# A change to a kernel

A Trainium2 kernel in raw Bass. Each change is traced through the code before it is run; then its result is given, and at the end why.

## The inputs

From the reference program:

~~~python
D_MODEL = 1024
BATCH = 1
SEQ = 512
DEPTH = 2
N_MIXERS = 2
N_RWKV_LAYERS = (DEPTH + 1) // 2
N_ATTN_LAYERS = DEPTH // 2
RWKV_HEAD_SIZE = 64
RWKV_HEADS = D_MODEL // RWKV_HEAD_SIZE
RWKV_DECAY_LORA = max(32, int(round(1.8 * D_MODEL ** 0.5 / 32)) * 32)
RWKV_AAA_LORA = max(32, int(round(1.8 * D_MODEL ** 0.5 / 32)) * 32)
RWKV_MV_LORA = max(32, int(round(1.3 * D_MODEL ** 0.5 / 32)) * 32)
RWKV_GATE_LORA = max(32, int(round(0.6 * D_MODEL ** 0.8 / 32)) * 32)
RWKV_LN_EPS = 64e-5
ATTN_HEAD_DIM = 64
ATTN_HEADS = D_MODEL // ATTN_HEAD_DIM
DILATION_PAIRS = ((128, 1), (512, 4), (2048, 16))
N_GROUPS = len(DILATION_PAIRS)
BAND_BLOCK = max(w // d for w, d in DILATION_PAIRS)
NUM_BUCKETS = 32
MAX_DISTANCE = max(w for w, _ in DILATION_PAIRS)
NEG_INF = -1e30
D_FF = -(-8 * D_MODEL // (3 * 256)) * 256
RMS_EPS = 1e-6
kernel_name = "hybrid_rwkv7_dilated_attn_trunk"
~~~

The reference program's inputs, by name, type and shape:

~~~text
x: float32 [1, 512, 1024]
mix_norm: float32 [2, 1024]
ffn_norm: float32 [2, 1024]
ffn_w_in: float32 [2, 1024, 5632]
ffn_w_out: float32 [2, 2816, 1024]
rwkv_mu: float32 [1, 6, 1024]
rwkv_w_rkv: float32 [1, 3, 1024, 1024]
rwkv_w0: float32 [1, 1024]
rwkv_w1: float32 [1, 1024, 64]
rwkv_w2: float32 [1, 64, 1024]
rwkv_a0: float32 [1, 1024]
rwkv_a1: float32 [1, 1024, 64]
rwkv_a2: float32 [1, 64, 1024]
rwkv_v0: float32 [0, 1024]
rwkv_v1: float32 [0, 1024, 32]
rwkv_v2: float32 [0, 32, 1024]
rwkv_g1: float32 [1, 1024, 160]
rwkv_g2: float32 [1, 160, 1024]
rwkv_k_k: float32 [1, 1024]
rwkv_k_a: float32 [1, 1024]
rwkv_r_k: float32 [1, 1024]
rwkv_ln_w: float32 [1, 1024]
rwkv_ln_b: float32 [1, 1024]
rwkv_w_o: float32 [1, 1024, 1024]
attn_w_qkv: float32 [1, 1024, 9216]
attn_q_gain: float32 [1, 3, 64]
attn_k_gain: float32 [1, 3, 64]
attn_w_o: float32 [1, 1024, 1024]
rel_bias: float32 [32, 48]
~~~

## The kernel

This version passes the check below. Parts that the changes do not touch are left out, as marked.

~~~python
import math
from contextlib import ExitStack
import numpy as np
import concourse.bass as bass
from concourse import mybir
F32 = mybir.dt.float32
F32R = mybir.dt.float32r
ALU = mybir.AluOpType
ACT = mybir.ActivationFunctionType
P = 128
S = 512
D = 1024
KC = D // P
HD = 64
NHP = D // P
NT = S // P
CH = 64
NCH = S // CH
F = 2816
FC = F // P
# ... lines 21 to 24 left out
RAW = 2
PAN = 3
# ... lines 27 to 34 stand in the diff
PAN_WO1 = PAN_QKV + 9 * NHP
# ... lines 36 to 41 stand in the diff
N_LEV = 6
C_HALF = C_LEV + (N_LEV - 1) * CH
C_RESET = C_HALF + CH
C_OH = C_RESET + 512
N_CONST = C_OH + 3 * 384
def shape_constants():
# ... lines 48 to 54 left out
    row, col = (i % CH)[:, None], np.arange(CH)[None, :]
    c[:, C_SCORE:C_SCORE + CH] = -1.0 * (row < col)
    c[:, C_SCORE + CH:C_SCORE + P] = row <= col
    for e in range(2):
        flipped = (col % 2 == 1) & (row == col - 1)
        plain = (row % 2 == 1) & (col == row - 1)
# ... lines 61 to 68 left out
    for g in range(3):
# ... lines 70 to 80 left out
        at = C_OH + g * 384
# ... lines 82 to 89 left out
O_RAW = 0
O_WHI = O_RAW + RAW * 1024
O_WLO = O_WHI + PAN * 1024
O_CON = O_WLO + PAN * 1024
O_PV = O_CON + 512
N_PV = len(VECS) * KC + 6 + 5
O_SM = O_PV + 160
O_RSTD = O_SM + 96
O_X = O_RSTD + S
O_A = O_X + KC * S
O_B = O_A + 2 * KC * S
TOTAL = 53120
K_EPS, K_LNEPS, K_KKB, K_ONE, K_ZERO = range(len(VECS) * KC + 6, N_PV)
O_TW = O_B
O_TA = O_TW + S
O_TG = O_TA + S
O_C1 = O_TG + 2 * S
O_H = O_C1
# ... lines 108 to 117 stand in the diff
O_LWG = O_LWA + 2 * 2 * P
O_AR = O_LWG + 2 * 2 * P
O_BT = O_AR + 2 * 2 * S
O_KT = O_BT + 2 * S
O_BN = O_KT + 2 * S
# ... lines 123 to 127 left out
O_EM = O_EP + NCH * (CH + 1)
O_Q1 = O_EM + S
O_RN = O_Q1 + S
O_KK = O_RN + S
O_KS = O_KK + S
# ... lines 133 to 140 left out
O_PQ = O_XI + S
O_R2 = O_PQ + 2 * S
O_GT = O_R2 + S
# ... lines 144 to 149 stand in the diff
O_NT1 = O_A
O_FT = O_A + 6 * S
# ... lines 152 to 172 left out
def trunk(nc, xT, stream, lora_out, pvec, const, rel33, out):
    with ExitStack() as ctx:
# ... lines 175 to 188 left out
        banks = [ctx.enter_context(nc.psum_tensor(f"bank{i}", [P, 512], F32)) for i in range(8)]
        bias_rows = nc.dram_tensor("bias_rows", [3 * 16 * 384], F32, kind="Internal").ap()
# ... lines 191 to 196 left out
        def f(off, n=S, lo=0, hi=P):
            return window(as_f32, off, n, lo, hi)
        def r(off, n=S, lo=0, hi=P):
            return window(as_f32r, off, n, lo, hi)
        def rf(off, n=S, lo=0, hi=P):
            return r(off, n, lo, hi).bitcast(F32)
        def con(c, n=P, lo=0, hi=P):
            return f(O_CON + c, n, lo, hi)
        def vec(name, k, lo=0, hi=P):
            return f(O_PV + VECS.index(name) * KC + k, 1, lo, hi)
        def kol(c, lo=0, hi=P):
            return f(O_PV + c, 1, lo, hi)
        def xk(k):
            return f(O_X + k * S)
# ... lines 211 to 245 stand in the diff
        SIDE = {0: [("w", 1), ("kk", 1), ("b_tr", 0), ("bonus", 1), ("akv", 0), ("mean", -1), ("var", -1),
                    ("first", 1), ("bsc", 1), ("ksc", 1), ("g", -1)],
                1: [("a", 1), ("v_tr", 0), ("a_tr", 0), ("k_tr", 0), ("akv", 0), ("first", 1), ("bsc", 1), ("ksc", 1)]}
        SIDE_TURN = {b: {use: n for n, use in enumerate(each_iteration(SIDE[b]))} for b in SIDE}
        def side_read(eng, b, name, hp):
# ... lines 251 to 257 stand in the diff
        def flip_turn(hp, h, g):
# ... lines 259 to 274 left out
        def att_read(eng, b, name, hp):
# ... lines 276 to 283 stand in the diff
                return PAN_QKV + t - T_QKV
            return PAN_OUT1 + (FC * (t - T_OUT1 + 1) - 1) // 8
        def full(eng, t):
            eng.wait_ge(s["dense"], TILE_AT[t])
        def freed(t):
            return s[f"tile_free{t % 2}"]
        block = ctx.enter_context(nc.Block())
        @block.sync
        def _(sp):
            for k in range(KC):
                sp.dma_start(hk(k), xT[k * P:(k + 1) * P, :]).then_inc(s[f"x_in{k}"], 16)
# ... lines 295 to 310 stand in the diff
                    sp.wait_ge(s["a_ps"], hp - 1)
                sp.dma_start(f(O_LWA + hp % 2 * 2 * P, 2 * P).rearrange("p (l n) -> p l n", l=2),
                             lora_out[:, 0:2, hp * P:(hp + 1) * P]).then_inc(s[f"lwa_in{hp % 2}"], 16)
            def output_gate_weights(hp):
                if hp >= 2:
                    sp.wait_ge(s["g_ps"], hp - 1)
                sp.dma_start(f(O_LWG + hp % 2 * 2 * P, 2 * P).rearrange("p (l n) -> p l n", l=2),
                             lora_out[:, 2:4, hp * P:(hp + 1) * P]).then_inc(s[f"lwg_in{hp % 2}"], 16)
# ... lines 319 to 322 left out
            sp.wait_ge(s["bias_dma"], 48)
            for g in range(3):
                rows = bias_rows[g * 16 * 384:(g + 1) * 16 * 384]
                copies = bias_copies[g * 16 * P * 384:(g + 1) * 16 * P * 384]
# ... lines 327 to 339 stand in the diff
                panel(p)
                hp, i = divmod(p - PAN_QKV, 9)
                if 0 <= hp < NHP and i in (7, 8):
                    h = i - 7
                    if hp == 0 and h == 0:
                        sp.wait_ge(s["bias_rep"], 48)
# ... lines 346 to 359 left out
        def _(pe):
            def mm(out, lhsT, rhs, start=True, stop=True):
                return nc.tensor.matmul(out, lhsT, rhs, start=start, stop=stop, skip_group_check=True)
            def flip(out, in_):
                return nc.tensor.transpose(out, in_, con(C_ID))
            def product(t, q0, rhs_hi, rhs_lo, chunks, gate=None, gate0=0):
                if t >= 2:
                    pe.wait_ge(freed(t), t // 2)
# ... lines 368 to 379 stand in the diff
                    if col == 7 or j == chunks - 1:
                        last.then_inc(s["dense"], 1)
            def norm_sum(n):
                pe.wait_ge(s["sq_sum"], KC * (n + 1))
# ... lines 384 to 404 stand in the diff
            def half(off, e, n=CH):
                return f(off, n, CH * e, CH * (e + 1))
# ... lines 407 to 415 left out
            def key_norm_sum(hp):
                fill(0, "kk", hp)
                pe.wait_ge(s["kk_sq"], hp + 1)
                mm(banks[0][:, :], con(C_HEAD), f(O_Q1)).then_inc(s["kk_ps"], 1)
            def bonus_sum(hp):
                fill(0, "bonus", hp)
                pe.wait_ge(s["rk"], hp + 1)
# ... lines 423 to 430 stand in the diff
                pe.wait_ge(s["ar_a"], hp + 1)
# ... lines 432 to 582 left out
                last.then_inc(s["ry_ps"], 1)
# ... lines 584 to 590 stand in the diff
                    if hp:
                        pe.wait_ge(s["y_sb"], hp)
                else:
# ... lines 594 to 600 stand in the diff
                fill(0, "mean", hp)
                pe.wait_ge(s["y_sb"], hp + 1)
                mm(banks[0][:, :], con(C_MEAN), f(O_Y)).then_inc(s["mean_ps"], 1)
            def variance(hp):
                fill(0, "var", hp)
                pe.wait_ge(s["y_sq"], hp + 1)
                mm(banks[0][:, :], con(C_MEAN), f(O_Y)).then_inc(s["var_ps"], 1)
            def output_gate(hp):
# ... lines 609 to 611 left out
                mm(banks[0][:, :], f(lw, P), f(O_TG), True, False)
# ... lines 613 to 618 stand in the diff
                    gates(k + 1)
                if here:
                    off_diagonal(k, 1)
                if after:
# ... lines 623 to 650 stand in the diff
                    walk(k - 1, 6)
                if here:
# ... lines 653 to 684 stand in the diff
                for i in range(2 * FC):
                    product(t_in + i, 8 * (pan_in + i), lambda c: r(O_XG + c * S), lambda c: r(O_XG + (KC + c) * S),
# ... lines 687 to 709 left out
            def logits(hp, pair):
# ... lines 711 to 714 left out
                for e in range(2):
                    n = pair % 2 * 2 + e
                    for g in ((0,) if pair < 2 else (1, 2)):
                        first = P if pair < 2 and n == 0 else 0
# ... lines 719 to 797 left out
        def _(act):
            A = nc.scalar.activation
            ahead = [0]
# ... lines 801 to 861 stand in the diff
            def half(off, e, n=S):
                return f(off, n, CH * e, CH * (e + 1))
# ... lines 864 to 870 stand in the diff
                    act.wait_ge(s["bt"], hp)
                side(0, (s["w_ps"], hp + 1), f(O_SW), ACT.Sigmoid, bias=vec("w0", hp))
                side(1, (s["a_ps"], hp + 1), f(O_SA), ACT.Sigmoid, bias=vec("a0", hp))
            def key_norm(hp):
                side_read(act, 0, "kk", hp)
                A(f(O_RN), f(O_RN), ACT.Ln, scale=65536.0).then_inc(s["kk_ln"], 1)
# ... lines 877 to 935 left out
            def squares_of_centred(hp):
                side_read(act, 0, "mean", hp)
                A(f(O_Y), f(O_YC), ACT.Square).then_inc(s["y_sq"], 1)
            def deviation(hp):
                if hp:
                    act.wait_ge(s["fin"], hp)
# ... lines 942 to 950 stand in the diff
            for k in range(-1, NHP + 1):
                here, after, before = 0 <= k < NHP, k + 1 < NHP, k >= 1
# ... lines 953 to 958 stand in the diff
                    keep_inverse(k, 1)
                if after:
# ... lines 961 to 972 left out
                if here:
                    keep_a_k_v(k)
# ... lines 975 to 980 stand in the diff
                    deviation(k - 1)
                if here:
# ... lines 983 to 990 stand in the diff
# ... lines 991 to 993 left out
                    A(r(O_XG + m * S), f(base + i % 2 * S), ACT.Copy).then_inc(s["xg_hi"], 1)
# ... lines 995 to 1008 left out
            def free(ins, b):
                ins.then_inc(s[f"bank{b}_free"], 1)
# ... lines 1011 to 1030 left out
            def exps(hp, h, half):
                sm = O_SM + 40 * h
                act.wait_ge(s[f"neg_max{h}"], 2 * hp + half + 1)
                for n in range(4 * half, 4 * half + 4):
                    first = P if n == 0 else 0
# ... lines 1036 to 1091 left out
        def _(dve):
            V = nc.vector
# ... lines 1094 to 1104 stand in the diff
                if first:
                    V.tensor_copy(f(acc), f(sq)).then_inc(s["sq_sum"], 1)
                else:
                    dve.wait_ge(s["sq_sum"], i)
                    TT(f(acc), f(acc), f(sq), ALU.add).then_inc(s["sq_sum"], 1)
            for k in range(KC):
# ... lines 1111 to 1154 stand in the diff
                    mix_low(i)
            def free(ins, b):
                return ins.then_inc(s[f"bank{b}_free"], 1)
# ... lines 1158 to 1165 left out
            def key_norm(hp):
                dve.wait_ge(s["kk_ps"], hp + 1)
                free(TS(f(O_RN), banks[0][:, :], 1e-24, None, ALU.max), 0)
            def unit_key(hp):
# ... lines 1170 to 1176 stand in the diff
                STT(f(O_Q1), f(O_A + hp * S), vec("r_k", hp), f(O_KS), ALU.mult, ALU.mult).then_inc(s["rk"], 1)
            def scale_at(hp):
                return O_SM + (8, 16, 32)[hp % 3]
            def chunk_scales(hp):
                dve.wait_ge(s["ep"], hp + 1)
                TT(f(scale_at(hp), NCH - 1).rearrange("p (c o) -> p c o", o=1),
                   bc(f(O_EP + CH, NCH * (CH + 1) - CH), (CH + 1, NCH - 1), (1, 1)),
                   f(O_SM + 1, NCH - 1).rearrange("p (c o) -> p c o", o=1), ALU.mult).then_inc(s["scale"], 1)
            def bonus(hp):
# ... lines 1186 to 1192 stand in the diff
                    free(TT(bc(f(off + hp % 2 * 2 * S + h * S), (P, NT), (1, P)),
# ... lines 1194 to 1229 left out
            def readout(hp):
                dve.wait_ge(s["ry_ps"], hp + 1)
                for e in range(2):
# ... lines 1233 to 1235 left out
                    TT(bc(f(O_R2 + e * CH, S - e * CH), (P, NT), (1, CH)),
                       banks[4 + e][:, 0:4 * CH].rearrange("p (q i) -> p q i", q=NT),
                       bc(ar, (2 * P, NT), (1, CH)), ALU.add).then_inc(s["r2_sb"], 1)
            def walk(hp, c):
                dve.wait_ge(s["s_ps"], 6 * hp + c)
                STT(f(O_HB + c * P, P), banks[7][:, 0:P], f(scale_at(hp) + c, 1),
                    f(O_HB + c * P, P), ALU.mult, ALU.add).then_inc(s["s_sb"], 1)
# ... lines 1243 to 1259 stand in the diff
                .then_inc(s["one_ka"], 1)
            dve.wait_ge(s["zeroed"], 2)
            for k in range(-1, NHP + 1):
                here, after, before = 0 <= k < NHP, k + 1 < NHP, k >= 1
# ... lines 1264 to 1316 left out
                if after:
                    score_masks(k + 1, "bsc", O_BU)
# ... lines 1319 to 1324 stand in the diff
                def low(m):
# ... lines 1326 to 1425 left out
            def normalize(hp, h, half):
# ... lines 1427 to 1436 left out
                for n in range(4):
                    first = P if n == half == 0 else 0
# ... lines 1439 to 1484 left out
            for m in range(KC):
# ... lines 1486 to 1488 left out
                TT(xk(m), banks[t % 2][:, :], xk(m), ALU.add).then_inc(freed(t), 1)
        @block.gpsimd
# ... lines 1491 to 1499 stand in the diff
            pool.wait_ge(s["mask_in"], 16)
# ... lines 1501 to 1510 left out
            def gate_key(hp):
                side_read(pool, 1, "a", hp)
                if hp:
# ... lines 1514 to 1520 stand in the diff
                    pool.wait_ge(s["em"], hp)
# ... lines 1522 to 1552 left out
            def finish(hp):
# ... lines 1554 to 1556 left out
                TT(f(O_YC), f(O_YC), f(O_RS), ALU.mult).then_inc(s["y_step"], 1)
                pool.wait_ge(s["y_step"], 2 * hp + 1)
                TS(f(O_YC), f(O_YC), vec("ln_w", hp), vec("ln_b", hp), ALU.mult, ALU.add).then_inc(s["y_step"], 1)
                pool.wait_ge(s["y_step"], 2 * hp + 2)
# ... lines 1561 to 1567 stand in the diff
                    gate_key(k + 1)
# ... lines 1569 to 1573 left out
                    finish(k - 1)
# ... lines 1575 to 1582 stand in the diff
    a = {k: np.asarray(v) for k, v in inputs.items()}
    def tiles(w):
        k, m = w.shape
        return w.reshape(k // P, P, m // P, P).transpose(2, 0, 1, 3).reshape(-1, P, P)
    def padded(w, rows, cols):
        out = np.zeros((rows, cols), np.float32)
        out[:w.shape[0], :w.shape[1]] = w
        return out
# ... lines 1591 to 1598 stand in the diff
    g2 = a["rwkv_g2"][0]
# ... lines 1600 to 1606 left out
    at = len(vecs) * KC
    for g in range(3):
        pvec[:, at + g] = np.tile(a["attn_q_gain"][0, g], 2)
        pvec[:, at + 3 + g] = np.tile(a["attn_k_gain"][0, g], 2)
# ... lines 1611 to 1617 left out
    ins = [nc.dram_tensor(k, v.shape, mybir.dt.from_np(v.dtype), kind="ExternalInput").ap() for k, v in arrays.items()]
# ... lines 1619 to 1622 left out
~~~

## The check

Each version is built for the chip and then run in the instruction-level simulator with its race detector on. The run must end, and the outputs must be finite and agree with the reference within bounds. A version can fail by a data race, a semaphore race, a deadlock, NaN or inf, wrong values, a read of memory that it has not written, or a refusal by the build. The simulator fills memory that was never written with NaN and refuses most reads of bytes that still belong to an earlier tile. The race detector takes semaphore waits and drains, with what follows from them, as order. Queue order serves between TensorE's matmuls and transposes, except in the row-tile case below; on another engine it does not order a compute instruction's write after an earlier compute instruction's read, whatever the distance. It also counts as data races, when nothing orders them, two engines on one PSUM bank and 32-partition quadrant, reads included; two matmuls from different row tiles of one tiling mode into one bank and quadrant; and two Pool instructions in which different Q7 cores both read or both write the same 16 partitions, the cores being counted from each operand's start partition. A wait on an engine's compute instruction covers its earlier compute instructions. Most reads of SBUF or PSUM bytes last written under another tensor's name are refused, padding included.

## Change 1, to the kernel above

~~~diff
--- before.py
+++ after.py
@@ -27,8 +27,10 @@
 LEAD = PAN - 1
 VECS = ["mix0", "ffn0", "mix1", "ffn1", "mu0", "mu1", "mu2", "mu3", "mu4", "mu5",
         "w0", "a0", "k_k", "k_a", "r_k", "ln_w", "ln_b"]
-PAN_R, PAN_W, PAN_K, PAN_V, PAN_A, PAN_G = 0, 8, 9, 17, 25, 26
-PAN_WO0 = 28
+PAN_K, PAN_V, PAN_W, PAN_R, PAN_A, PAN_G = 0, 2, 3, 4, 12, 13
+PAN_PROJ = PAN_G + 2
+N_PROJ = 2 * NHP - 3
+PAN_WO0 = PAN_PROJ + N_PROJ
 PAN_IN0 = PAN_WO0 + KC
 PAN_OUT0 = PAN_IN0 + 2 * FC
 PAN_QKV = PAN_OUT0 + FC
@@ -36,6 +38,13 @@
 PAN_IN1 = PAN_WO1 + KC
 PAN_OUT1 = PAN_IN1 + 2 * FC
 N_PAN = PAN_OUT1 + FC
+N_SPLIT = N_PAN - PAN_R - N_PROJ
+def is_split(p):
+    return PAN_R <= p < PAN_PROJ or p >= PAN_WO0
+def split_of(p):
+    return p - PAN_R if p < PAN_PROJ else p - PAN_R - N_PROJ
+def panel_of(q):
+    return q + PAN_R if q < PAN_PROJ - PAN_R else q + PAN_R + N_PROJ
 C_ID, C_ONES, C_HEAD, C_MEAN = 0, 128, 256, 384
 C_SCORE, C_FIRST = 512, 640
 C_LEV = 768
@@ -108,10 +117,11 @@
 O_XX = O_H + (KC + 1) * S
 O_XM = O_XX + KC * S
 O_TMP = O_XM + 4 * KC * S
-O_OH = O_TMP + 4 * S
+N_TMP = 3
+O_OH = O_XM + 3 * KC * S
 O_REL = O_OH + 3 * 384
 O_E = O_REL + 48
-assert O_E + 384 <= TOTAL
+assert O_E + 3 * 384 <= O_TMP
 O_CM = O_C1
 N_CM = C_OH - C_SCORE
 O_LWA = O_CM + N_CM
@@ -144,6 +154,9 @@
 O_HB = O_GT + NCH * P
 O_Y = O_HB + NCH * P
 O_YC = O_Y + S
+O_KIN = O_YC + S
+O_VIN = O_KIN + 2 * S
+assert O_VIN + 2 * S <= TOTAL and O_TMP + N_TMP * S <= O_KIN
 O_RS = O_RSTD
 O_NT0 = O_BU
 assert O_YC + S <= TOTAL and O_NT0 >= O_B + 2 * KC * S
@@ -211,35 +224,43 @@
         def hk(k, shift=0):
             return f(O_H + k * (S + 1) + 1 - shift)
         NORM_SUM = banks[7]
-        MIX_ORDER = [0, 3, 1, 2, 4, 5]
-        MIX_END = [PAN_W, PAN_K, PAN_V, PAN_A, PAN_G, PAN_WO0]
-        MIX_HI = [O_XM, O_A + KC * S, O_XM + 2 * KC * S, O_XM, O_XM + 2 * KC * S, O_XX]
-        MIX_LO = [O_XM + KC * S, O_X, O_XM + 3 * KC * S, O_XM + KC * S, O_XM + 3 * KC * S, None]
+        O_MIXK, O_MIXV, O_MIXW = O_A + KC * S, O_X, O_XM + 2 * KC * S
+        MIX_ORDER = [0, 4, 5]
+        MIX_END = [PAN_A, PAN_G, PAN_PROJ]
+        MIX_HI = [O_XM, O_XM + 2 * KC * S, O_XX]
+        MIX_LO = [O_XM + KC * S, O_XM + 3 * KC * S, None]
         def mix_hi(j, k):
             return r(MIX_HI[j] + k * S)
         def mix_lo(j, k):
             return r(MIX_LO[j] + k * S) if MIX_LO[j] is not None else r(O_H + k * (S + 1) + 1)
-        MIXED_AT = {2: [8, 9, 10], 3: [11, 12, 13], 4: [14, 15], 5: [16, 17], 6: [18, 19], 7: [20, 21], 8: [22, 23],
-                    17: [32, 33], 18: [34, 35], 19: [36, 37], 20: [38, 39],
-                    21: [40, 41], 22: [42, 43], 23: [44, 45], 24: [46, 47]}
-        MIXED_AT.update({9 + n: [24 + n] for n in range(KC)})
+        MIXED_AT = {PAN_R + n: [KC + 3 * n + i for i in range(3) if 3 * n + i < 2 * KC] for n in range(6)}
         NORM_TMP = [O_NT0, O_NT1, O_NT1]
-        T_WO0, T_IN0 = PAN_WO0, PAN_WO0 + KC
+        def kin(hp):
+            return f(O_KIN + hp % 2 * S)
+        def vin(hp):
+            return O_VIN + hp % 2 * S
+        def proj_of_key(hp):
+            return 2 * hp - 3
+        def proj_of_value(hp):
+            return 2 * hp - 2
+        T_WO0 = PAN_PROJ
+        T_IN0 = T_WO0 + KC
         T_OUT0 = T_IN0 + 2 * FC
         T_QKV = T_OUT0 + KC
         T_WO1 = T_QKV + 9 * NHP
         T_IN1 = T_WO1 + KC
         T_OUT1 = T_IN1 + 2 * FC
         TILE_AT, PANEL_AT, steps = [], [], 0
-        for chunks, tiles in ((KC, T_OUT0), (FC, KC), (KC, T_OUT1 - T_QKV), (FC, KC)):
-            for n in range(chunks * tiles):
+        for chunks, tiles in ((KC, T_WO0), (KC, -N_PROJ), (KC, KC + 2 * FC), (FC, KC), (KC, T_OUT1 - T_QKV), (FC, KC)):
+            for n in range(chunks * abs(tiles)):
                 if n % 8 == 7 or n % chunks == chunks - 1:
                     steps += 1
                 if n % 8 == 7:
                     PANEL_AT.append(steps)
-                if n % chunks == chunks - 1:
+                if n % chunks == chunks - 1 and tiles > 0:
                     TILE_AT.append(steps)
         assert len(PANEL_AT) == N_PAN
+        YO_AT = {NHP - 2: [0, 1, 2], NHP - 1: [3, 4, 5], NHP: [6, 7]}
         def each_iteration(uses):
             return [(name, k + ahead) for k in range(-1, NHP + 1) for name, ahead in uses
                     if 0 <= k + ahead < NHP]
@@ -251,7 +272,7 @@
             eng.wait_ge(s[f"bank{b}_free"], SIDE_TURN[b][name, hp] + 1)
         def projected(eng):
             for b in range(2):
-                eng.wait_ge(s[f"tile_free{b}"], PAN_WO0 // 2)
+                eng.wait_ge(s[f"tile_free{b}"], (T_WO0 + 1 - b) // 2)
         GROUPS = [[("A", 0, 1), ("A", 1, 0), ("A", 1, 1), ("A", 2, 0)], [("A", 2, 1), ("A", 3, 0), ("A", 3, 1)],
                   [("B", 0, 0), ("B", 0, 1), ("B", 1, 0), ("B", 1, 1)],
                   [("B", 2, 0), ("B", 2, 1), ("B", 3, 0), ("B", 3, 1)]]
@@ -276,8 +297,10 @@
             eng.wait_ge(s[f"bank{b}_free"], att_turn(b, name, hp) + 1)
         NORM_ACC = [O_TMP + 2 * S] + [x + 5 * S for x in NORM_TMP]
         def p_of(t):
+            if t < T_WO0:
+                return t
             if t < T_OUT0:
-                return t
+                return t + N_PROJ
             if t < T_QKV:
                 return PAN_OUT0 + (FC * (t - T_OUT0 + 1) - 1) // 8
             if t < T_OUT1:
@@ -295,16 +318,18 @@
                 if k == 0:
                     sp.dma_start(f(O_CON, 512), const[:, 0:512]).then_inc(s["con_in"], 16)
                     sp.dma_start(f(O_PV, N_PV), pvec).then_inc(s["con_in"], 16)
-            def panel(p):
-                if p >= RAW:
-                    sp.wait_ge(s["w_lo"], p - RAW + 1)
-                sp.dma_start(f(O_RAW + p % RAW * 1024, 1024), stream[p]).then_inc(s[f"w_raw{p % RAW}"], 16)
-            for p in range(PAN_WO0 + RAW):
-                panel(p)
-                if p == 1:
+                if k == 3:
                     sp.dma_start(f(O_OH, 3 * 384, 0, 33), const[0:33, C_OH:C_OH + 3 * 384]).then_inc(s["oh_in"], 16)
                     sp.dma_start(f(O_REL, 48, 0, 33), rel33).then_inc(s["oh_in"], 16)
-            full(sp, PAN_WO0 - 1)
+            def panel(p):
+                if p >= RAW and is_split(p - RAW):
+                    sp.wait_ge(s["w_lo"], split_of(p - RAW) + 1)
+                elif p >= RAW:
+                    sp.wait_ge(s["dense"], PANEL_AT[p - RAW])
+                sp.dma_start(f(O_RAW + p % RAW * 1024, 1024), stream[p]).then_inc(s[f"w_raw{p % RAW}"], 16)
+            for p in range(PAN_PROJ + RAW):
+                panel(p)
+            full(sp, T_WO0 - 1)
             sp.dma_start(f(O_CM, N_CM), const[:, C_SCORE:C_OH]).then_inc(s["mask_in"], 16)
             def gate_weights(hp):
                 if hp >= 2:
@@ -327,13 +352,15 @@
                 sp.dma_start(copies.rearrange("(h i u) -> h i u", h=16, i=P),
                              bass.AP(tensor=rows.tensor, offset=g * 16 * 384, ap=[[384, 16], [0, P], [1, 384]]))\
                     .then_inc(s["bias_rep"], 16)
-            gate_weights(2)
-            for hp in range(2, NHP):
-                if hp + 1 < NHP:
-                    gate_weights(hp + 1)
-                output_gate_weights(hp)
-            side_read(sp, 0, "bonus", NHP - 1)
-            sp.wait_ge(s["v_tr"], NHP)
+            for k in range(-1, NHP - 1):
+                if k + 3 < NHP:
+                    gate_weights(k + 3)
+                for p in (PAN_PROJ + 2 * (k + 2), PAN_PROJ + 2 * (k + 2) + 1):
+                    if p < PAN_WO0 + RAW:
+                        panel(p)
+                if k >= 1:
+                    output_gate_weights(k + 1)
+            sp.wait_ge(s["dense"], PANEL_AT[PAN_PROJ + proj_of_value(NHP - 1)])
             for k in range(KC):
                 sp.dma_start(xk(k), xT[k * P:(k + 1) * P, :]).then_inc(s["x_again"], 16)
             for p in range(PAN_WO0 + RAW, N_PAN):
@@ -368,12 +395,13 @@
                 bank = banks[t % 2]
                 for j in range(chunks):
                     p, col = divmod(q0 + j, 8)
+                    q = split_of(p)
                     if j == 0 or col == 0:
-                        pe.wait_ge(s["w_lo"], p + 1)
+                        pe.wait_ge(s["w_lo"], q + 1)
                     if gate:
                         pe.wait_ge(s[gate], gate0 + j + 1)
-                    w_hi = r(O_WHI + p % PAN * 1024 + col * P, P)
-                    w_lo = r(O_WLO + p % PAN * 1024 + col * P, P)
+                    w_hi = r(O_WHI + q % PAN * 1024 + col * P, P)
+                    w_lo = r(O_WLO + q % PAN * 1024 + col * P, P)
                     mm(bank[:, :], w_hi, rhs_hi(j), j == 0, False)
                     mm(bank[:, :], w_hi, rhs_lo(j), False, False)
                     last = mm(bank[:, :], w_lo, rhs_hi(j), False, j == chunks - 1)
@@ -384,21 +412,46 @@
                 if n:
                     pe.wait_ge(s["ln_norm"], n)
                 mm(NORM_SUM[:, :], con(C_ONES), f(NORM_ACC[n])).then_inc(s["norm_ps"], 1)
+            pe.wait_ge(s["oh_in"], 32)
+            for g in range(3):
+                mm(banks[2 + g][0:16, 0:384], f(O_REL + 16 * g, 16, 0, 33),
+                   f(O_OH + 384 * g, 384, 0, 33)).then_inc(s["bias_ps"], 1)
             pe.wait_ge(s["con_in"], 32)
             norm_sum(0)
-            t = 0
-            for j in range(6):
+            def raw(p, c):
+                return f(O_RAW + p % RAW * 1024 + c * P, P)
+            def plain(t, mixed, gate):
+                if t >= 2:
+                    pe.wait_ge(freed(t), t // 2)
+                pe.wait_ge(s[f"w_raw{t % RAW}"], 16 * (t // RAW + 1))
+                for c in range(KC):
+                    pe.wait_ge(s[gate], c + 1)
+                    last = mm(banks[t % 2][:, :], raw(t, c), f(mixed + c * S), c == 0, c == KC - 1)
+                last.then_inc(s["dense"], 1)
+            plain(PAN_K, O_MIXK, "mix_k")
+            plain(PAN_K + 1, O_MIXK, "mix_k")
+            plain(PAN_V, O_MIXV, "mix_v")
+            plain(PAN_W, O_MIXW, "mix_w")
+            t = PAN_R
+            for j in range(3):
                 first = t
                 while t < MIX_END[j]:
                     product(t, 8 * t, lambda c, j=j: mix_hi(j, c), lambda c, j=j: mix_lo(j, c), KC,
                             "mix_lo" if t == first else None, KC * j)
                     t += 1
-            pe.wait_ge(s["oh_in"], 32)
-            for g in range(3):
-                if g:
-                    pe.wait_ge(s["bias_sb"], g)
-                mm(banks[6][0:16, 0:384], f(O_REL + 16 * g, 16, 0, 33),
-                   f(O_OH + 384 * g, 384, 0, 33)).then_inc(s["bias_ps"], 1)
+            def project(k, step):
+                n, c = 2 * (k + 1) + step // KC, step % KC
+                if n >= N_PROJ:
+                    return
+                p = PAN_PROJ + n
+                if c == 0:
+                    pe.wait_ge(s[f"w_raw{p % RAW}"], 16 * (p // RAW + 1))
+                    if n:
+                        pe.wait_ge(s["proj_sb"], n)
+                mixed = O_MIXK if n % 2 else O_MIXV
+                last = mm(banks[6][:, :], raw(p, c), f(mixed + c * S), c == 0, c == KC - 1)
+                if c == KC - 1:
+                    last.then_inc(s["dense"], 1)
             def fill(b, name, hp):
                 if SIDE_TURN[b][name, hp]:
                     pe.wait_ge(s[f"bank{b}_free"], SIDE_TURN[b][name, hp])
@@ -423,8 +476,10 @@
                 mm(banks[0][:, :], con(C_HEAD), f(O_Q1)).then_inc(s["bonus_ps"], 1)
             def value_flip(hp):
                 fill(1, "v_tr", hp)
+                if hp:
+                    pe.wait_ge(s["proj_sb"], proj_of_value(hp) + 1)
                 for q in range(NT):
-                    last = flip(banks[1][:, q * P:(q + 1) * P], f(O_X + hp * S + q * P, P))
+                    last = flip(banks[1][:, q * P:(q + 1) * P], f(vin(hp) + q * P, P))
                 last.then_inc(s["v_tr"], 1)
             def removal_flip(hp):
                 fill(1, "a_tr", hp)
@@ -584,7 +639,6 @@
             def walk(hp, c):
                 state = f(O_HB + (c - 1) * P, P)
                 if c == 1:
-                    pe.wait_ge(s["bias_sb"], 3)
                     pe.wait_ge(s["g_sb"], 4 * (hp + 1))
                     pe.wait_ge(s["h_sb"], 4 * (hp + 1))
                     pe.wait_ge(s["r2_sb"], 2 * (hp + 1))
@@ -594,7 +648,8 @@
                     pe.wait_ge(s["s_sb"], 6 * hp + c - 1)
                 if c < NCH - 1:
                     mm(banks[7][:, 0:P], f(O_GT + c * P, P), state).then_inc(s["s_ps"], 1)
-                last = mm(banks[6][:, c * CH:(c + 1) * CH], state, f(O_R2 + c * CH, CH))
+                at = P + (c - 1) * CH if c < NCH - 1 else 0
+                last = mm(banks[7][:, at:at + CH], state, f(O_R2 + c * CH, CH))
                 if c == NCH - 1:
                     last.then_inc(s["y_ps"], 1)
             def mean(hp):
@@ -613,6 +668,7 @@
                 mm(banks[0][:, :], f(lw + P, P, 0, GLORA - P), f(O_TG + S, S, 0, GLORA - P),
                    False, True).then_inc(s["g_ps"], 1)
             projected(pe)
+            pe.wait_ge(s["bias_sb"], 3)
             for k in range(-1, NHP + 1):
                 here, after, before = 0 <= k < NHP, k + 1 < NHP, k >= 1
                 if after:
@@ -623,28 +679,34 @@
                     key_norm_sum(k + 1)
                 if before:
                     walk(k - 1, 1)
+                project(k, 0)
                 if here:
                     value_flip(k)
                     next_inverse(k, 1)
                 if before:
                     walk(k - 1, 2)
+                project(k, 1)
                 if here:
                     off_diagonal(k, 2)
                 if before:
                     walk(k - 1, 3)
+                project(k, 2)
                 if here:
                     removal_flip(k)
                     b_flip(k)
                     next_inverse(k, 2)
                 if before:
                     walk(k - 1, 4)
+                project(k, 3)
                 if here:
                     off_diagonal(k, 3)
                 if before:
                     walk(k - 1, 5)
+                project(k, 4)
                 if here:
                     k_flip(k)
                     next_inverse(k, 3)
+                project(k, 5)
                 if after:
                     bonus_sum(k + 1)
                 if before:
@@ -653,32 +715,45 @@
                     off_diagonal(k, 4)
                 if before:
                     walk(k - 1, 7)
+                project(k, 6)
                 if here:
                     a_k_v(k)
                     next_inverse(k, 4)
                 if before:
                     mean(k - 1)
+                project(k, 7)
                 if here:
                     off_diagonal(k, 5)
                 if before:
                     variance(k - 1)
+                project(k, 8)
                 if here:
                     next_inverse(k, 5)
+                    project(k, 9)
                     solve(k)
                 if after:
                     first_inverse(k + 1)
+                if not here:
+                    project(k, 9)
+                project(k, 10)
+                project(k, 11)
                 if here:
                     transitions(k)
                     readout(k)
+                project(k, 12)
                 if after:
                     b_scores(k + 1)
+                project(k, 13)
+                if after:
                     k_scores(k + 1)
+                project(k, 14)
                 if before:
                     output_gate(k - 1)
+                project(k, 15)
             for b in range(2):
                 pe.wait_ge(s[f"bank{b}_free"], len(SIDE_TURN[b]))
             for m in range(KC):
-                product(T_WO0 + m, 8 * (PAN_WO0 + m), lambda c: r(O_A + c * S), lambda c: r(O_A + (KC + c) * S),
+                product(T_WO0 + m, 8 * (PAN_WO0 + m), lambda c: r(O_A + (KC + c) * S), lambda c: r(O_A + c * S),
                         KC, "yo_lo" if m == 0 else None)
             norm_sum(1)
             def feed_forward(n, t_in, pan_in, t_out, pan_out, norm_next):
@@ -801,61 +876,65 @@
             def exp_ln_tables():
                 nc.scalar.preload_act_table_set("natural_log_exp_and_others")
             def split_high(panel):
-                while ahead[0] <= min(panel, N_PAN - 1):
-                    p = ahead[0]
+                while ahead[0] < N_SPLIT and panel_of(ahead[0]) <= panel:
+                    q = ahead[0]
+                    p = panel_of(q)
                     act.wait_ge(s[f"w_raw{p % RAW}"], 16 * (p // RAW + 1))
-                    if p >= PAN:
-                        act.wait_ge(s["dense"], PANEL_AT[p - PAN])
-                    A(r(O_WHI + p % PAN * 1024, 1024), f(O_RAW + p % RAW * 1024, 1024), ACT.Copy)\
+                    if q >= PAN:
+                        act.wait_ge(s["dense"], PANEL_AT[panel_of(q - PAN)])
+                    A(r(O_WHI + q % PAN * 1024, 1024), f(O_RAW + p % RAW * 1024, 1024), ACT.Copy)\
                         .then_inc(s["w_hi"], 1)
                     ahead[0] += 1
             def rsqrt_norm(n):
-                nc.scalar.preload_act_table_set("natural_log")
+                if n:
+                    nc.scalar.preload_act_table_set("natural_log")
+                else:
+                    exp_ln_tables()
                 act.wait_ge(s["norm_ps"], n + 1)
                 A(f(O_RSTD), NORM_SUM[:, :], ACT.Ln, bias=kol(K_EPS), scale=1.0 / D).then_inc(s["ln_norm"], 1)
                 act.wait_ge(s["ln_norm"], n + 1)
                 A(f(O_RSTD), f(O_RSTD), ACT.Exp, scale=-0.5).then_inc(s["rstd"], 1)
             def round_mixed(i):
                 act.wait_ge(s["mix_t"], i + 1)
-                A(mix_hi(*divmod(i, KC)), f(O_TMP + i % 4 * S), ACT.Copy).then_inc(s["mix_hi"], 1)
+                A(mix_hi(*divmod(i, KC)), f(O_TMP + i % N_TMP * S), ACT.Copy).then_inc(s["mix_hi"], 1)
             for k in range(KC):
                 act.wait_ge(s[f"x_in{k}"], 16)
                 if k >= 2:
                     act.wait_ge(s["sq_sum"], k - 1)
                 A(f(O_TMP + k % 2 * S), hk(k), ACT.Square).then_inc(s["sq"], 1)
             act.wait_ge(s["con_in"], 32)
-            split_high(0)
             rsqrt_norm(0)
             for k in range(KC):
                 act.wait_ge(s["h"], k + 1)
                 if k == 0:
                     act.wait_ge(s["one_mu"], 1)
                 A(f(O_XX + k * S), hk(k), ACT.Identity, scale=f(O_SM + 48 + k, 1)).then_inc(s["h_part"], 1)
-                if k:
-                    round_mixed(k - 1)
-            round_mixed(KC - 1)
-            split_high(LEAD)
+            for g in range(3):
+                act.wait_ge(s["bias_ps"], g + 1)
+                A(f(O_E + g * 384, 384, 0, 16), banks[2 + g][0:16, 0:384], ACT.Copy).then_inc(s["bias_sb"], 1)
+            for g in range(3):
+                act.wait_ge(s["bias_sb"], g + 1)
+                rows = bias_rows[g * 16 * 384:(g + 1) * 16 * 384].rearrange("(h u) -> h u", h=16)
+                act.dma_start(rows, f(O_E + g * 384, 384, 0, 16)).then_inc(s["bias_dma"], 16)
+            def take(t, off, func=ACT.Copy):
+                full(act, t)
+                A(f(off), banks[t % 2][:, :], func).then_inc(freed(t), 1)
+            take(PAN_K, O_KIN)
+            take(PAN_K + 1, O_KIN + S)
+            split_high(PAN_R + 1)
+            for i in range(4):
+                round_mixed(i)
+            take(PAN_V, O_VIN)
+            for i in range(4, KC):
+                round_mixed(i)
+            take(PAN_W, O_TW, ACT.Tanh)
             OUT = {PAN_R + k: (O_A + k * S, ACT.Copy) for k in range(KC)}
-            OUT.update({PAN_K + k: (O_A + (KC + k) * S, ACT.Copy) for k in range(KC)})
-            OUT.update({PAN_V + k: (O_X + k * S, ACT.Copy) for k in range(KC)})
-            OUT.update({PAN_W: (O_TW, ACT.Tanh), PAN_A: (O_TA, ACT.Copy),
-                        PAN_G: (O_TG, ACT.Sigmoid), PAN_G + 1: (O_TG + S, ACT.Sigmoid)})
-            for t in range(PAN_WO0):
-                split_high(t + LEAD)
+            OUT.update({PAN_A: (O_TA, ACT.Copy), PAN_G: (O_TG, ACT.Sigmoid), PAN_G + 1: (O_TG + S, ACT.Sigmoid)})
+            for t in range(PAN_R, PAN_PROJ):
+                split_high(min(t + LEAD, PAN_PROJ - 1))
                 for i in MIXED_AT.get(t, []):
                     round_mixed(i)
-                full(act, t)
-                off, func = OUT[t]
-                A(f(off), banks[t % 2][:, :], func).then_inc(freed(t), 1)
-            for g in range(3):
-                act.wait_ge(s["bias_ps"], g + 1)
-                if g:
-                    act.wait_ge(s["bias_dma"], 16 * g)
-                A(f(O_E, 384, 0, 16), banks[6][0:16, 0:384], ACT.Copy).then_inc(s["bias_sb"], 1)
-                act.wait_ge(s["bias_sb"], g + 1)
-                rows = bias_rows[g * 16 * 384:(g + 1) * 16 * 384].rearrange("(h u) -> h u", h=16)
-                act.dma_start(rows, f(O_E, 384, 0, 16)).then_inc(s["bias_dma"], 16)
-            act.wait_ge(s["bias_dma"], 48)
+                take(t, *OUT[t])
             def side(b, ready, out, func=ACT.Copy, in_=None, **kw):
                 act.wait_ge(*ready)
                 return A(out, banks[b][:, :] if in_ is None else in_, func, **kw).then_inc(s[f"bank{b}_free"], 1)
@@ -864,7 +943,9 @@
             def key_squares(hp):
                 if hp:
                     act.wait_ge(s["bonus_ps"], hp)
-                A(f(O_Q1), f(O_A + (KC + hp) * S), ACT.Square, scale=vec("k_k", hp)).then_inc(s["kk_sq"], 1)
+                if hp >= 2:
+                    act.wait_ge(s["proj_sb"], proj_of_key(hp) + 1)
+                A(f(O_Q1), kin(hp), ACT.Square, scale=vec("k_k", hp)).then_inc(s["kk_sq"], 1)
             def gates(hp):
                 if hp:
                     act.wait_ge(s["cs"], hp)
@@ -942,9 +1023,23 @@
                 side(0, (s["var_ps"], hp + 1), f(O_RS), ACT.Ln, bias=kol(K_LNEPS))
                 side_read(act, 0, "var", hp)
                 A(f(O_RS), f(O_RS), ACT.Exp, scale=-0.5).then_inc(s["y_rs"], 1)
+            def keep_projected_key(hp):
+                n = proj_of_key(hp)
+                act.wait_ge(s["dense"], PANEL_AT[PAN_PROJ + n])
+                act.wait_ge(s["kk"], hp - 1)
+                act.wait_ge(s["kp"], hp - 1)
+                A(kin(hp), banks[6][:, :], ACT.Copy).then_inc(s["proj_sb"], 1)
+            def keep_projected_value(hp):
+                n = proj_of_value(hp)
+                act.wait_ge(s["dense"], PANEL_AT[PAN_PROJ + n])
+                if hp >= 2:
+                    act.wait_ge(s["v_tr"], hp - 1)
+                    side_read(act, 0, "bonus", hp - 2)
+                A(f(vin(hp)), banks[6][:, :], ACT.Copy).then_inc(s["proj_sb"], 1)
             def output_high(hp):
+                act.wait_ge(s["dense"], PANEL_AT[PAN_PROJ + proj_of_key(NHP - 1)])
                 side_read(act, 0, "g", hp)
-                A(r(O_A + hp * S), f(O_YC), ACT.Copy).then_inc(s["yo_hi"], 1)
+                A(r(O_A + (KC + hp) * S), f(O_A + hp * S), ACT.Copy).then_inc(s["yo_hi"], 1)
             projected(act)
             for it in range(2):
                 act.wait_ge(s["zeroed"], it + 1)
@@ -953,6 +1048,9 @@
                 if after:
                     key_squares(k + 1)
                     gates(k + 1)
+                if 0 <= k < NHP - 2:
+                    keep_projected_key(k + 2)
+                if after:
                     exp_ln_tables()
                 if here:
                     keep_value(k)
@@ -975,6 +1073,8 @@
                     keep_inverse(k, 4)
                 if before:
                     squares_of_centred(k - 1)
+                if k + 2 < NHP:
+                    keep_projected_value(k + 2)
                 if here:
                     keep_inverse(k, 5)
                 if before:
@@ -983,8 +1083,10 @@
                     keep_solution(k)
                     keep_transitions(k)
                     keep_readout(k)
-                if before:
-                    output_high(k - 1)
+                for hp in YO_AT.get(k, []):
+                    output_high(hp)
+                if k >= NHP - 2:
+                    split_high(PAN_WO0 + 1)
             def residual(n, t0):
                 for m in range(KC):
                     split_high(p_of(t0 + m) + LEAD)
@@ -1094,11 +1196,11 @@
             TT, STT, TS = V.tensor_tensor, V.scalar_tensor_tensor, V.tensor_scalar
             ahead = [0]
             def split_low(panel):
-                while ahead[0] <= min(panel, N_PAN - 1):
-                    p = ahead[0]
-                    dve.wait_ge(s["w_hi"], p + 1)
-                    TT(r(O_WLO + p % PAN * 1024, 1024), f(O_RAW + p % RAW * 1024, 1024),
-                       rf(O_WHI + p % PAN * 1024, 1024), ALU.subtract).then_inc(s["w_lo"], 1)
+                while ahead[0] < N_SPLIT and panel_of(ahead[0]) <= panel:
+                    q = ahead[0]
+                    dve.wait_ge(s["w_hi"], q + 1)
+                    TT(r(O_WLO + q % PAN * 1024, 1024), f(O_RAW + panel_of(q) % RAW * 1024, 1024),
+                       rf(O_WHI + q % PAN * 1024, 1024), ALU.subtract).then_inc(s["w_lo"], 1)
                     ahead[0] += 1
             def add_squares(i, sq, acc, first):
                 dve.wait_ge(s["sq"], i + 1)
@@ -1111,44 +1213,50 @@
                 V.memset(f(O_H + k * (S + 1), 1), 0.0).then_inc(s["pad"], 1)
             for k in range(KC):
                 add_squares(k, O_TMP + k % 2 * S, NORM_ACC[0], k == 0)
-            split_low(0)
             dve.wait_ge(s["rstd"], 1)
             dve.wait_ge(s["con_in"], 32)
             dve.wait_ge(s["pad"], KC)
-            TS(f(O_SM + 48, KC), f(O_PV + VECS.index("mu0") * KC, KC), -1.0, 1.0, ALU.mult, ALU.add)\
+            TS(f(O_SM + 48, KC), f(O_PV + VECS.index("mu1") * KC, KC), -1.0, 1.0, ALU.mult, ALU.add)\
                 .then_inc(s["one_mu"], 1)
             for k in range(KC + 1):
                 if k < KC:
                     STT(hk(k), hk(k), vec("mix0", k), f(O_RSTD), ALU.mult, ALU.mult).then_inc(s["h"], 1)
                 if k:
                     dve.wait_ge(s["h_part"], k)
-                    if k > 4:
-                        dve.wait_ge(s["mix_lo"], k - 4)
-                    STT(f(O_TMP + (k - 1) % 4 * S), hk(k - 1, 1), vec("mu0", k - 1), f(O_XX + (k - 1) * S),
-                        ALU.mult, ALU.add).then_inc(s["mix_t"], 1)
-            def differences(first, last):
-                for k in range(first, last):
+                    STT(f(O_MIXK + (k - 1) * S), hk(k - 1, 1), vec("mu1", k - 1), f(O_XX + (k - 1) * S),
+                        ALU.mult, ALU.add).then_inc(s["mix_k"], 1)
+            for k in range(KC + 1):
+                if k < KC:
+                    dve.wait_ge(s["mix_k"], k + 1)
                     TT(f(O_XX + k * S), hk(k, 1), hk(k), ALU.subtract).then_inc(s["xx"], 1)
+                if k:
+                    dve.wait_ge(s["xx"], k)
+                    STT(f(O_MIXV + (k - 1) * S), f(O_XX + (k - 1) * S), vec("mu2", k - 1), hk(k - 1),
+                        ALU.mult, ALU.add).then_inc(s["mix_v"], 1)
+            for k in range(KC):
+                STT(f(O_MIXW + k * S), f(O_XX + k * S), vec("mu3", k), hk(k), ALU.mult, ALU.add)\
+                    .then_inc(s["mix_w"], 1)
             def mix(i):
                 j, k = divmod(i, KC)
-                dve.wait_ge(s["xx"], k + 1)
-                dve.wait_ge(s["mix_lo"], i - 3)
-                STT(f(O_TMP + i % 4 * S), f(O_XX + k * S), vec(f"mu{MIX_ORDER[j]}", k), hk(k),
+                if i >= N_TMP:
+                    dve.wait_ge(s["mix_lo"], i - N_TMP + 1)
+                STT(f(O_TMP + i % N_TMP * S), f(O_XX + k * S), vec(f"mu{MIX_ORDER[j]}", k), hk(k),
                     ALU.mult, ALU.add).then_inc(s["mix_t"], 1)
             def mix_low(i):
                 dve.wait_ge(s["mix_hi"], i + 1)
                 j, k = divmod(i, KC)
-                TT(mix_lo(j, k), f(O_TMP + i % 4 * S), rf(MIX_HI[j] + k * S), ALU.subtract).then_inc(s["mix_lo"], 1)
-            for t in range(PAN_WO0):
-                split_low(t + LEAD)
-                if t < 2:
-                    if t == 0:
-                        dve.wait_ge(s["mix_t"], KC)
-                    differences(4 * t, 4 * t + 4)
-                if t == PAN_K:
-                    dve.wait_ge(s["dense"], PANEL_AT[PAN_W - 1])
-                if t == PAN_V:
-                    dve.wait_ge(s["dense"], PANEL_AT[PAN_V - 1])
+                TT(mix_lo(j, k), f(O_TMP + i % N_TMP * S), rf(MIX_HI[j] + k * S), ALU.subtract)\
+                    .then_inc(s["mix_lo"], 1)
+            split_low(PAN_R + 1)
+            for i in range(KC + 1):
+                if i < KC:
+                    mix(i)
+                if i:
+                    mix_low(i - 1)
+            full(dve, PAN_W)
+            dve.wait_ge(s["bias_dma"], 48)
+            for t in range(PAN_R, PAN_PROJ):
+                split_low(min(t + LEAD, PAN_PROJ - 1))
                 for i in MIXED_AT.get(t, []):
                     mix(i)
                 for i in MIXED_AT.get(t, []):
@@ -1170,7 +1278,7 @@
                 dve.wait_ge(s["kk_rs"], hp + 1)
                 if hp:
                     dve.wait_ge(s["bt"], hp)
-                STT(f(O_KK), f(O_A + (KC + hp) * S), vec("k_k", hp), f(O_RN), ALU.mult, ALU.mult).then_inc(s["kk"], 1)
+                STT(f(O_KK), kin(hp), vec("k_k", hp), f(O_RN), ALU.mult, ALU.mult).then_inc(s["kk"], 1)
             def bonus_terms(hp):
                 dve.wait_ge(s["kp"], hp + 1)
                 dve.wait_ge(s["kk_ps"], hp + 1)
@@ -1186,7 +1294,9 @@
                 dve.wait_ge(s["bonus_ps"], hp + 1)
                 if hp >= 3:
                     dve.wait_ge(s["fin"], hp - 2)
-                free(TT(f(O_BN + hp % 3 * S), banks[0][:, :], xk(hp), ALU.mult), 0)
+                if hp:
+                    dve.wait_ge(s["proj_sb"], proj_of_value(hp) + 1)
+                free(TT(f(O_BN + hp % 3 * S), banks[0][:, :], f(vin(hp)), ALU.mult), 0)
             def score_masks(hp, name, off):
                 dve.wait_ge(s[f"{name}_ps"], hp + 1)
                 for h in range(2):
@@ -1243,17 +1353,19 @@
             def add_states(hp):
                 dve.wait_ge(s["y_ps"], hp + 1)
                 dve.wait_ge(s["y0_sb"], 2 * (hp + 1))
-                TT(f(O_Y + CH, S - CH), f(O_Y + CH, S - CH), banks[6][:, CH:S], ALU.add).then_inc(s["y_sb"], 1)
+                n = S - P
+                TT(f(O_Y + CH, n), f(O_Y + CH, n), banks[7][:, P:S], ALU.add)
+                TT(f(O_Y + CH + n, CH), f(O_Y + CH + n, CH), banks[7][:, 0:CH], ALU.add).then_inc(s["y_sb"], 1)
             def centre(hp):
                 dve.wait_ge(s["mean_ps"], hp + 1)
                 if hp:
-                    dve.wait_ge(s["yo_hi"], hp)
-                    dve.wait_ge(s["yo_lo"], hp)
+                    side_read(dve, 0, "g", hp - 1)
                 free(TT(f(O_YC), f(O_Y), banks[0][:, :], ALU.subtract), 0)
             def gated(hp):
                 dve.wait_ge(s["fin"], hp + 1)
                 dve.wait_ge(s["g_ps"], hp + 1)
-                free(TT(f(O_YC), f(O_YC), banks[0][:, :], ALU.mult), 0)
+                dve.wait_ge(s["ar_r"], hp + 1)
+                free(TT(f(O_A + hp * S), f(O_YC), banks[0][:, :], ALU.mult), 0)
             projected(dve)
             dve.wait_ge(s["mask_in"], 16)
             TS(f(O_SM + 24, KC), f(O_PV + VECS.index("k_a") * KC, KC), -1.0, 1.0, ALU.mult, ALU.add)\
@@ -1319,6 +1431,8 @@
                     score_masks(k + 1, "ksc", O_KU)
                 if before:
                     gated(k - 1)
+                if k >= NHP - 2:
+                    split_low(PAN_WO0 + 1)
             def residual(n, t0):
                 base = NORM_TMP[n]
                 gain = ["ffn0", "mix1", "ffn1"][n]
@@ -1491,9 +1605,6 @@
         def _(pool):
             TT, TS = nc.gpsimd.tensor_tensor, nc.gpsimd.tensor_scalar
             STT = nc.gpsimd.scalar_tensor_tensor
-            for k in range(KC):
-                pool.wait_ge(s["mix_hi"], k + 1)
-                TT(mix_lo(0, k), f(O_TMP + k % 4 * S), rf(MIX_HI[0] + k * S), ALU.subtract).then_inc(s["mix_lo"], 1)
             projected(pool)
             pool.memset(f(O_GT, NCH * P), 0.0).then_inc(s["zeroed"], 1)
             pool.memset(f(O_HB, NCH * P), 0.0).then_inc(s["zeroed"], 1)
@@ -1514,7 +1625,9 @@
                     pool.wait_ge(s["rk"], hp)
                 TS(f(O_KS), f(O_SA), vec("k_a", hp), f(O_SM + 24 + hp, 1), ALU.mult, ALU.add).then_inc(s["kscale"], 1)
                 pool.wait_ge(s["kscale"], hp + 1)
-                TT(f(O_KS), f(O_KS), f(O_A + (KC + hp) * S), ALU.mult).then_inc(s["kp"], 1)
+                if hp >= 2:
+                    pool.wait_ge(s["proj_sb"], proj_of_key(hp) + 1)
+                TT(f(O_KS), f(O_KS), kin(hp), ALU.mult).then_inc(s["kp"], 1)
             def centred_decays(hp):
                 pool.wait_ge(s["cs"], hp + 1)
                 if hp:
@@ -1561,7 +1674,7 @@
                 TT(f(O_YC), f(O_YC), f(O_BN + hp % 3 * S), ALU.add).then_inc(s["fin"], 1)
             def output_low(hp):
                 pool.wait_ge(s["yo_hi"], hp + 1)
-                TT(r(O_A + (KC + hp) * S), f(O_YC), rf(O_A + hp * S), ALU.subtract).then_inc(s["yo_lo"], 1)
+                TT(r(O_A + hp * S), f(O_A + hp * S), rf(O_A + (KC + hp) * S), ALU.subtract).then_inc(s["yo_lo"], 1)
             for k in range(-1, NHP + 1):
                 after, before = k + 1 < NHP, k >= 1
                 if after:
@@ -1575,8 +1688,8 @@
                 if after:
                     first_units(k + 1)
                     b_units(k + 1)
-                if before:
-                    output_low(k - 1)
+                for hp in YO_AT.get(k, []):
+                    output_low(hp)
 def kernel(**inputs):
     import concourse.bacc as bacc
     from concourse.bass_utils import run_bass_kernel_spmd as run
@@ -1591,8 +1704,10 @@
     w_in = [a["ffn_w_in"][i].reshape(D, 2, FC, P).transpose(0, 2, 1, 3).reshape(D, 2 * F) for i in range(2)]
     qkv = a["attn_w_qkv"][0].reshape(D, 9, NHP, P).transpose(0, 2, 1, 3).reshape(D, 9 * D)
     g1 = padded(a["rwkv_g1"][0], D, 2 * P)
-    parts = [a["rwkv_w_rkv"][0, 0], padded(a["rwkv_w1"][0], D, P), a["rwkv_w_rkv"][0, 1],
-             a["rwkv_w_rkv"][0, 2], padded(a["rwkv_a1"][0], D, P), g1, a["rwkv_w_o"][0], w_in[0],
+    wk, wv = (a["rwkv_w_rkv"][0, i].reshape(D, NHP, P) for i in (1, 2))
+    projections = [w for hp in range(1, NHP) for w in (wv[:, hp], wk[:, hp + 1] if hp + 1 < NHP else None)]
+    parts = [wk[:, 0], wk[:, 1], wv[:, 0], padded(a["rwkv_w1"][0], D, P), a["rwkv_w_rkv"][0, 0],
+             padded(a["rwkv_a1"][0], D, P), g1, *projections[:N_PROJ], a["rwkv_w_o"][0], w_in[0],
              a["ffn_w_out"][0], qkv, a["attn_w_o"][0], w_in[1], a["ffn_w_out"][1]]
     stream = np.concatenate([tiles(w) for w in parts])
     stream = np.ascontiguousarray(stream.reshape(N_PAN, 8, P, P).transpose(0, 2, 1, 3)).reshape(N_PAN, P, 8 * P)
~~~

### Trace

1. The diff, hunk by hunk.
   - Panel constants: order becomes K, K, V, W, R, A, G, G (0 to 14), then 13 projection panels (15 to 27). PAN_WO0 stays 28. `is_split`, `split_of` and `panel_of` are new.
   - Offsets: `N_TMP = 3`; O_OH moves to O_XM + 3*KC*S; O_E grows to three rows; O_KIN and O_VIN are added.
   - Mix tables, `kin`, `vin`, T_WO0, TILE_AT, PANEL_AT, YO_AT, `projected`, `p_of`.
   - SP: panel waits on `w_lo` or `dense`; projection panels are interleaved with gate weights.
   - PE: bias products into banks 2 to 4, `plain`, `project` into bank 6, `value_flip` source, and `walk` moved from bank 6 to bank 7.
   - ACT: split numbering, bias copies, `take`, kept projections, `output_high` into the upper half of O_A.
   - DVE: mixes, `vin`/`kin` reads, `add_states` from bank 7, `gated` into O_A.
   - Pool: first mixing removed, key source, `output_low`.
   - Host: `parts` reordered.

2. Space. O_B = 21760, O_H = 23808, O_XX = 28416, O_XM = 32512, O_TMP = 48896. O_OH = 44800, O_REL = 45952, O_E = 46000, and its end is 47152, below 48896. O_TMP + 3*512 = 50432. The chain leading to O_YC is left out, so the O_KIN asserts cannot be totalled. TOTAL = 53120 needs O_KIN <= 51072.

3. Stream order. `projections` yields V1, K2, V2, K3, ..., V6, K7, V7, None, cut to 13. `proj_of_value(1)` = 0, `proj_of_key(2)` = 1, `proj_of_key(7)` = 11, `proj_of_value(7)` = 12. `mixed = O_MIXK if n % 2 else O_MIXV` agrees with these.

4. Do the first panels deadlock? SP panel 2 waits `dense` >= 1, panel 4 waits 3, panel 5 waits 4. PE `plain(PAN_V)` needs `tile_free0` >= 1, which `take(PAN_K, O_KIN)` gives, and `plain(PAN_W)` needs `tile_free1` >= 1, from the second take. Both takes precede `split_high(PAN_R + 1)`, which needs raw panel 5, so `dense` reaches 4 without the V take. DVE supplies `mix_v` and `mix_w` before its `split_low(5)`. This closes.

5. Early buffers. The tables at O_OH overlap MIX_LO[1], first written for i >= 8. DVE runs `dve.wait_ge(s["bias_dma"], 48)` before those mixes. MIX_HI[1] overlaps O_MIXW; `full(dve, PAN_W)` orders the later mixes after the W product. The TMP slots recycle through `mix_lo` >= i - 2. `projected` asks for 8 and 7 frees, which tiles 0 to 14 give.

6. Projection ring. At PE iteration k, n = 2(k+1) is value k+2 and n+1 is key k+3. ACT keeps key k+2, then value k+2, in iteration k.
   - k = -1: PE does n = 0, then for n = 1 waits `proj_sb` >= 1, given by `keep_projected_value(1)` at ACT k = -1.
   - k = 0: n = 2 waits `proj_sb` >= 2, given by `keep_projected_key(2)`, which waits `kk` >= 1 and `kp` >= 1, from head pair 0.
   - k = 5: n = 12; n = 13 returns at once.
   
   SP loads 17 and 18 at k = -1, waiting for `dense` of 15 and 16, and at k = 5 stops at panel 29. Bank 6 is written again only after `proj_sb`. No cycle appears.

7. Output halves. `output_high` overwrites O_MIXK only after `PANEL_AT[PAN_PROJ + 11]`, the last key product. SP reloads O_X after the dense step of n = 12, the last value product. Both close.

8. `walk` columns. For c = 1 to 6, `at = P + (c - 1) * CH` gives 128, 192, ..., 448, the last ending at 512. c = 7 goes to 0:64. The columns are disjoint from the state product at 0:128 for c <= 6. For c = 7, PE first waits `s["s_sb"]` >= 6*hp + 6, so DVE has consumed the state product of c = 6. `add_states` reads 128:512 and 0:64 after `y_ps`, and the next head pair waits `y_sb`. The addresses are right. Each product is its own group, so clearing written-bits harms no accumulation.

9. Does the bank itself remain exclusive? For c = 1, hp = 0, PE runs:
   `mm(banks[7][:, 0:P], f(O_GT + c * P, P), state).then_inc(s["s_ps"], 1)`
   `last = mm(banks[7][:, at:at + CH], state, f(O_R2 + c * CH, CH))`
   The first completes and raises `s_ps` to 1. The second writes bank 7, columns 128:192, all quadrants. DVE `walk(0, 1)` runs `dve.wait_ge(s["s_ps"], 6 * hp + c)`, that is >= 1, and its STT reads `banks[7][:, 0:P]`.
   A wait on the first matmul covers earlier PE instructions, not the one after it. PE waits for nothing between the two matmuls, so DVE's read and PE's second write are unordered.

10. Could something else order them? PE's wait on `s_sb` >= 1 comes only at c = 2, after the second matmul of c = 1 has been issued. On the DVE side the only printed wait in `walk` is on `s_ps`. Any earlier DVE wait would have to rest, directly or through another engine's wait, on a PE increment on or after this second matmul. Within the walk, its own increment is only `y_ps` at c = 7, and c = 2 cannot start until DVE's read has finished; the PE work between c = 1 and c = 2 is `project(k, 0)`, `value_flip` and `next_inverse`. An unprinted DVE wait on that work might cover some trip. For c = 6 to 7, or wherever DVE walks directly, no printed line provides it. Before the change the second product went to bank 6, so DVE and PE were on different banks and `s_ps` sufficed.

11. Do disjoint columns excuse it? The Trainium skill's PSUM page states that a TensorE write and a VectorE read in one bank and quadrant collide even at disjoint columns, and asks for semaphores by bank and quadrant. The check counts the same as a data race.

12. Remaining places. `add_states` issues two TTs on disjoint ranges; the second carries `y_sb`, which covers the earlier one. `gated` writes O_A + hp*S after `ar_r`, and `output_high` then waits for its bank 0 free. `value_flip` and `bonus` wait for `proj_sb` >= `proj_of_value(hp)` + 1, and the slot is refilled only after `v_tr` and the bonus read. Nothing further is found there.

13. Weighing. The numbering, projection ring and buffer lifetimes hold where printed. The fault is in bank 7: six times per head pair, PE's second product has no printed order against DVE's read of the state product. The first is met in iteration k = 1, in `walk(0, 1)`. The forecast is a data race, as a PSUM bank conflict between TensorE and VectorE.

Verdict before the run: it fails with a data race (chance of passing: 5 in 100).

### Result

The version failed with a data race.

~~~text
PsumBankConflict: PSUM bank conflict (core 0): DVE READ(bank7) and the earlier PE WRITE(bank7) both use PSUM bank 7, partitions 0-31, and nothing orders them: the earlier instruction is PE instruction #905 and engine DVE is only synchronized with PE instructions through #904.
Prior Instruction I-1773 :  PE Matmult out=[dt.float32@bank7_set+128:[[512, 128], [1, 64]]] in=[dt.float32@f37768_set+9280:[[15352, 128], [1, 64]], dt.float32@f37768_set+10752:[[15352, 128], [1, 128]]] start_tensor_calc=True stop_tensor_calc=True tile_size=(128, 128) tile_position=(0, 0) 
Current Instruction I-15875 : DVE TensorScalarPtr wait:S[s_ps]>=1 out=[dt.float32@f37768_set+10880:[[15352, 128], [1, 128]]] in=[dt.float32@bank7_set:[[512, 128], [1, 128]], dt.float32@f0_set+8873:[[13568, 128], [1, 1]], dt.float32@f37768_set+10880:[[15352, 128], [1, 128]]] op0=AluOpType.mult reverse0=False op1=AluOpType.add reverse1=False apply_transpose=False is_tensor_scalar_addr=False is_scalar_tensor_tensor=True is_tensor_tensor_scan=False negate_second_output=False  update:S[s_sb]++1
~~~

## Why change 1 failed

Another version passed the same check. Against the failing version:

~~~diff
--- before.py
+++ after.py
@@ -646,11 +646,11 @@
                         pe.wait_ge(s["y_sb"], hp)
                 else:
                     pe.wait_ge(s["s_sb"], 6 * hp + c - 1)
+                at = P + (c - 1) * CH if c < NCH - 1 else 0
+                last = mm(banks[7][:, at:at + CH], state, f(O_R2 + c * CH, CH))
                 if c < NCH - 1:
                     mm(banks[7][:, 0:P], f(O_GT + c * P, P), state).then_inc(s["s_ps"], 1)
-                at = P + (c - 1) * CH if c < NCH - 1 else 0
-                last = mm(banks[7][:, at:at + CH], state, f(O_R2 + c * CH, CH))
-                if c == NCH - 1:
+                else:
                     last.then_inc(s["y_ps"], 1)
             def mean(hp):
                 fill(0, "mean", hp)
~~~

The change moves the readout product from bank 6 to bank 7, beside the state product. In the failing `walk`, for c = 1 to 6, PE first issues `mm(banks[7][:, 0:P], ...).then_inc(s["s_ps"], 1)` and only then `last = mm(banks[7][:, at:at + CH], ...)`. DVE's `walk` waits for `s["s_ps"]` and reads `banks[7][:, 0:P]`. That wait covers PE through the state product, #904. The readout product, #905, writes `bank7_set+128` and comes after it, so nothing orders it against the DVE read waiting on `S[s_ps]>=1`. This is c = 1 of head pair 0. The columns are disjoint, but bank and quadrant are shared. Before the change, `banks[6]` as target kept the two apart.

The repair issues the readout product first, so the `s_ps` increment on the later state product covers both. PE's next write to bank 7 follows its wait for `s["s_sb"]`. At c = 7 there is no state product, and `else:` puts `y_ps` on the readout product. This adds a real order and cures the race.

The message and the Trainium skill's PSUM page agree on the rule. That page reports `PSUM_COLLISION`, wrong reads and dropped writes when TensorE writes and VectorE accesses overlap in one bank and quadrant, disjoint columns included. A chip can be harmed whenever the two overlap in time; not run.

The trace in hindsight. The forecast was right. Steps 9 and 11 decided it: PE's second product follows the `s_ps` increment in the same bank, and disjoint columns do not excuse it. Step 10 left open that "An unprinted DVE wait on that work might cover some trip", a doubt about left-out lines; the message settles it for c = 1 of head pair 0, where DVE is synchronized only through #904. Whether each of the other trips also lacks an order is not run. Step 2 could not total O_KIN, and the build's acceptance settles that assert. Steps 6, 7 and 12, on the projection ring and buffer reuse, are supported by the other version's pass in the simulator.

To carry over. When a product is moved into a PSUM bank that another engine reads, check that the reader's wait covers the last matmul into that bank and quadrant before the read, as an increment on it or on a later matmul does, even if the columns are disjoint.
